# A change to a kernel

A Trainium2 kernel in raw Bass. Each change is traced through the code before it is run; then its result is given, and at the end why.

## The inputs

From the reference program:

~~~python
D_MODEL = 2048
BATCH = 1
SEQ = 256
DEPTH = 1
PLE_DIM = 256
D_MIX = D_MODEL
MLSTM_HEADS = 4
MLSTM_HEAD_DIM = (D_MIX // 2) // MLSTM_HEADS
MLSTM_WIDTH = MLSTM_HEADS * MLSTM_HEAD_DIM
MLSTM_CHUNK = 64
FOX_HEADS = 8
FOX_HEAD_DIM = (D_MIX - MLSTM_WIDTH) // FOX_HEADS
FOX_WIDTH = FOX_HEADS * FOX_HEAD_DIM
FOX_BLOCK = 128
D_FF = ((8 * D_MODEL // 3 + 255) // 256) * 256
CONV_WIDTH = 3
EPS = 1e-6
IN_SIZES = (MLSTM_WIDTH, MLSTM_WIDTH, MLSTM_WIDTH, MLSTM_WIDTH, MLSTM_HEADS, MLSTM_HEADS,
            FOX_WIDTH, FOX_WIDTH, FOX_WIDTH, FOX_HEADS)
IN_TOTAL = sum(IN_SIZES)
D_MIX_2 = D_MODEL
CONV_W = D_MIX_2 // 2
CONV_GROUPS = 16
GLA_HEADS = 4
GLA_DV = D_MIX_2 - CONV_W
HEAD_V = GLA_DV // GLA_HEADS
GLA_DK = GLA_DV // 2
HEAD_K = GLA_DK // GLA_HEADS
GATE_RANK = 16
GATE_TAU = 16
CHUNK = 64
CONV_K = 3
D_FF_2 = 5632
D_IN = 3 * CONV_W + 2 * GLA_DK + 2 * GLA_DV + GATE_RANK
_drawn_inputs = setup_inputs
def setup_inputs(seed=0):
    out = dict(first_inputs(seed))
    for name, value in second_inputs(seed + 1).items():
        if name != "x":
            out[name + "_2"] = value
    return out
def setup_inputs(seed=0):
    import zlib
    import numpy as np
    out = dict(_drawn_inputs(seed))
    spreads = {}
    factors = {'mlstm_out_g': 7.127,
     'fox_q_g': 8.0,
     'fox_k_g': 8.0,
     'ffn_norm_g': 3.949,
     'conv_b': 5.588,
     'ple_norm_g': 200.0,
     'b_mod_2': 4.752,
     'mix_pre_w_2': 12.787,
     'mix_post_w_2': 42.672,
     'gate_w2_2': 3.214,
     'gate_b_2': 200.0,
     'gla_norm_w_2': 200.0,
     'ffn_pre_w_2': 19.517,
     'ffn_post_w_2': 43.632}
    for name, (base, spread) in spreads.items():
        noise = np.random.default_rng([zlib.crc32(name.encode()), seed]).standard_normal(out[name].shape)
        drawn = base * np.exp(spread * noise) if base else spread * noise
        out[name] = __import__('jax').numpy.asarray(drawn.astype(out[name].dtype))
    for name, factor in factors.items():
        out[name] = (out[name] * factor).astype(out[name].dtype)
    return out
~~~

## The kernel

This version passes the check below. Parts that the changes do not touch are left out, as marked.

~~~python
from concourse import bass, mybir
F32 = mybir.dt.float32
F32R = mybir.dt.float32r
I32 = mybir.dt.int32
ALU = mybir.AluOpType
ACT = mybir.ActivationFunctionType
AX_X = mybir.AxisListType.X
P = 128
T = 256
D = 2048
KC = D // P
EPS = 1e-6
STRIP = 512
NB = STRIP // P
GK = 2
# ... lines 16 to 24 left out
MOD_HALVES = D // MOD_IN
# ... lines 26 to 28 left out
NORM_CHUNKS = (2, 2, 4, 4, 4)
# ... lines 30 to 43 left out
class Layer:
# ... lines 45 to 51 left out
        self.g0, self.n0, self.h0 = Layer.count_g, Layer.count_n, Layer.count_h
# ... lines 53 to 73 left out
    def mod_tiles(self, i, s, j):
        if self.mod is None:
            return ()
        if not self.unrolled:
            half = self.per_pair // 2
# ... lines 79 to 92 left out
    def end(self):
# ... lines 94 to 115 left out
class Steps:
    def __init__(self, eng, sem):
        self.eng, self.sem, self.n, self.i, self.per = eng, sem, 0, None, 0
    def mark(self, ins):
        ins.then_inc(self.sem, 1)
        self.n += 1
    def wait(self):
        self.eng.wait_ge(self.sem, self.n if self.i is None else self.i * self.per + (self.n - self.first * self.per))
    def do(self, ins):
        self.mark(ins)
        self.wait()
# ... lines 127 to 135 left out
def for_pairs(eng, layer, body, steps=None, per=0, peel=False):
# ... lines 137 to 148 left out
def two_block_kernel(nc, a, out):
    layers = plan_layers()
# ... lines 151 to 189 left out
    def sb(name, shape, dt=F32, over=None, skip=0):
        size = 4
        for n in shape[1:]:
            size *= n
        if over is None:
            offset = at[0]
            at[0] += -(-size // 32) * 32
        else:
            offset = place[over] + skip
        place[name] = offset
        return nc.alloc_sbuf_tensor_at(name, shape, dt, offset=offset)
# ... lines 201 to 205 left out
    xr = sb("xr", [P, 2, D])
# ... lines 207 to 215 left out
    mod_part = sb("mod_part", [P, MOD_HALVES, 6 * KC])
    mod_w = sb("mod_w", [P, MOD_RING, MOD_IN])
    c_row = sb("c_row", [P, D])
    conv_tmp = sb("conv_tmp", [P, NB, T], over="mod_w")
    ident = sb("ident", [P, P])
    ones = sb("ones", [P, P])
    causal = sb("causal", [P, P])
    causalT = sb("causalT", [P, P])
    up1_rstd = sb("up1_rstd", [P, T], over="causal")
    half = sb("half", [P, NB, T])
    act_out = sb("act_out", [P, NB, T])
# ... lines 227 to 233 stand in the diff
        return mix[:, :, :].rearrange("p b t -> p (b t)")[:, blk * T:blk * T + n]
    xn = mixcols(40, 2 * D).rearrange("p (t d) -> p t d", t=2)
    shifted = mix[:, 0:16, :]
    sig = mixcols(16, 2 * D).rearrange("p (t d) -> p t d", t=2)
    z1 = mixcols(16, 2 * D).rearrange("p (t d) -> p t d", t=2)
    p_rows = mixcols(12, 512).rearrange("p (t d) -> p t d", t=2)
    in1_diag = mixcols(56, T).rearrange("p (t n) -> p t n", t=2)
# ... lines 241 to 247 stand in the diff
        return stat[:, m, 0:8].rearrange("p (t k) -> p t k", k=4)[:, :, k0:k1]
    def mean_part(m):
        return stat[:, m, 8:10]
    def deviation(m, t=None):
        return stat[:, m, 10:12] if t is None else stat[:, m, 10 + t:11 + t]
    def rstd_of(m, t=None):
        return stat[:, m, 12:14] if t is None else stat[:, m, 12 + t:13 + t]
    def strip_cols(k):
        return slice(k * STRIP, (k + 1) * STRIP)
    OUTER = [(t, slice(h * (D // 2), (h + 1) * (D // 2))) for t in range(2) for h in range(2)]
    OUTER_LAST = OUTER[0:2] + [(1, strip_cols(k)) for k in range(4)]
# ... lines 259 to 272 left out
    evac_done = sem("evac_done")
    mod_full = [sem(f"mod_full{i}") for i in range(MOD_RING)]
    mod_used = sem("mod_used")
    names = """gain_loaded par_loaded c_loaded gate_loaded gate2_loaded p_loaded gw2_loaded consts cleared pad2_zeroed masks_made
        x_turned cact_made row_sq y_sq var_made std_made hn_hi x_ready
        diag_made rstd_spread rstd_copied xn_made xn_turned row_half gate_rstd gate_vec_made gate_vec_stored gain_row_loaded gain_row_0_loaded
        gate_hi gate_lo gate_ps gate_half gate_sum gate_ln gates_ready y_hi
        m_scores m_arg m_masked m_exp m_weighed m_num m_floor m_h m_sq m_ss m_var m_std m_og m_y
        f_sq f_var f_std f_scaled f_cols f_queries f_normed cols_turned cols_made
# ... lines 282 to 288 stand in the diff
    FOX_SQUARES = {(0, 3): ((0, 0, 0), (0, 0, 1)), (0, 4): ((0, 1, 0), (0, 1, 1)),
                   (2, 7): ((1, 0, 0),), (3, 0): ((1, 0, 1),), (3, 1): ((1, 1, 0),), (3, 4): ((1, 1, 1),)}
    FOX_NORM = {1: 0, 4: 1}
    FOX_PAIR = {2: 0, 3: 1, 5: 2, 6: 3}
    MLSTM = {7: 0, 8: 1, 10: 2, 11: 3}
    MLSTM_NORM = {8: 0, 9: 1, 11: 2}
    GLA_DECAY = {2: 0, 4: 1, 6: 2, 8: 3}
# ... lines 296 to 325 left out
    g_sq, g_sd, g_one = mix[:, 76:78, :], mix[:, 78, :], mix[:, 84, :]
    g_cum = mix[:, 72:76, :]
    g_log = mix[:, 76:80, :]
    g_qk = mix[:, 60:68, :]
# ... lines 330 to 343 left out
    shift_m, scale_m, gate_m, shift_f, scale_f, gate_f = (modT[:, k * KC:(k + 1) * KC] for k in range(6))
# ... lines 345 to 347 left out
    with block as block:
# ... lines 349 to 354 left out
            def stream(name):
                layer = layers[name]
                def pair(i):
                    for s in range(2):
                        for j in range(layer.G):
                            slot = layer.slot_int(i, s, j) if layer.unrolled else layer.slot(s, j)
                            if name == "in1a" and s == 0 and j in (0, 2, RING):
                                for k in {0: (0,), 2: (1,), RING: (2, 3)}[j]:
                                    load_x(k)
                            sp.wait_ge(lo_made, layer.group(i, s, j) + 1)
                            sp.dma_start(w_raw[:, slot, :, :], source[name](i, s, j)).then_inc(w_full[slot], 16)
                for_pairs(sp, layer, pair)
# ... lines 367 to 374 left out
        def _(pool):
# ... lines 376 to 397 left out
            pool.dma_start(c_row[:, :], a["c_2"].broadcast_to([P, D])).then_inc(S["c_loaded"], 16)
# ... lines 399 to 406 left out
            pool.wait_ge(evac_done, 2 + layers["down1"].end)
            pool.dma_start(g_raw2, a["gates_2"]).then_inc(S["gate2_loaded"], 16)
            pool.dma_start(gate_w2, a["gate_w2_2"][0]).then_inc(S["gw2_loaded"], 16)
            pool.wait_ge(evac_done, 2 + layers["in2"].n0 + 1)
# ... lines 411 to 423 left out
            pool.wait_ge(evac_done, 2 + layers["up2"].end)
# ... lines 425 to 427 left out
        def _(act):
            steps = Steps(act, S["act_step"])
            tally = Tally()
            def wait(name, by=1):
                act.wait_ge(S[name], tally.next(name, by))
            def split_hi(layer, i, s, j):
# ... lines 434 to 442 left out
                nc.scalar.activation(w_hi[:, slot, :, :], w_raw[:, slot, :, :], ACT.Copy).then_inc(hi_made, 1)
            def copy_half(layer, i, s):
# ... lines 445 to 448 left out
                nc.scalar.activation(half[:, :, :], PS[:, st:st + NB, T:2 * T], ACT.Copy).then_inc(half_made, 1)
            def stream(name, piece=None, side=None, evac=None, opening=None):
                layer = layers[name]
                def pair(i, first=False):
                    for s in range(2):
                        for j in range(layer.G):
                            if layer.lead > 1 and layer.last_strip(i, s):
                                if j == layer.G - layer.lead:
                                    evac(layer, i, s, 0)
                                if j == layer.G - 1:
                                    evac(layer, i, s, 1)
                            elif j == layer.G - 1:
                                if not layer.in_rows(i, s):
                                    copy_half(layer, i, s)
                                elif evac:
                                    evac(layer, i, s, None)
                            if not (layer.late and layer.from_end(i, s, j) == 1):
                                split_hi(layer, i, s, j)
                            if opening and s == 0 and (first or layer.unrolled and i == 0):
                                opening(j)
                            if piece and (s or not first):
                                piece(layer, i if s else i - 1, 1 - s, j)
                            if side:
                                side(2 * i + s, j)
                for_pairs(act, layer, pair, peel=piece is not None)
            def all_out(name):
                act.wait_ge(evac_done, 2 + layers[name].end)
            def row_squares(m, k, out=square_out):
                for t in range(2):
                    ins = nc.scalar.activation(out[:, t, :], xr[:, t, strip_cols(k)], ACT.Square, accum_out=part(m, t, k))
                ins.then_inc(S["row_sq"], 1)
            def half_squares(m, t, k, src, made, out=square_out):
                nc.scalar.activation(out[:, t, :], src, ACT.Square, accum_out=part(m, t, k)).then_inc(S[made], 1)
            def post_squares(m, half):
                def evac(layer, i, s, half_strip):
                    k = 2 * i + s
                    bank = 4 * ((layer.n0 + s) % 2)
                    for t in range(2) if half_strip is None else (half_strip,):
                        if half_strip == 0:
                            act.wait_ge(S["row_half"], half)
                        else:
                            act.wait_ge(w_used, layer.group(i, s, layer.G - 1) + 1 + RING)
                        half_squares(m, t, k, PS[:, bank + t, :], "y_sq")
# ... lines 492 to 501 stand in the diff
            def preload(func):
                steps.wait()
                steps.mark(nc.scalar.activation(table_of[:, :], ones[:, 0:1], func))
            def squares_beside(name, m):
                def side(n, j):
                    if n and j == 2:
                        act.wait_ge(evac_done, layers[name].n0 + n + 2)
                        row_squares(m, n - 1)
                return side
            def std(m, t=None):
                wait("var_made")
                nc.scalar.activation(deviation(m, t), deviation(m, t), ACT.Sqrt).then_inc(S["std_made"], 1)
            def norm_hi(name, gain, shift, q):
                c0, n = sum(NORM_CHUNKS[:q]), NORM_CHUNKS[q]
                wait("xn_turned")
                turned = norm_turned(name, q)
                for b in range(n):
                    c = c0 + b
                    to = xs[:, c, 0:T] if q < NORM_WHOLE else shifted[:, c, :]
                    ins = nc.scalar.activation(to, turned[:, b, :], ACT.Identity, scale=gain[:, c:c + 1], bias=shift[:, c:c + 1])
                if q >= NORM_WHOLE:
# ... lines 523 to 531 stand in the diff
                    if j < 2:
                        norm_hi(name, gain, shift, 3 + j)
                return opening
            def scaled_hi(src, gain, k, at=int):
                for b in range(NB):
                    c = NB * k + b
                    ins = nc.scalar.activation(xs[:, at(c), 0:T], src[:, b, :], ACT.Copy, scale=par[:, PCOL[gain] + c:PCOL[gain] + c + 1])
                ins.then_inc(S["hn_hi"], 1)
            def gate_hi(raw, n):
                for k in range(4):
                    nc.scalar.activation(g_hi[:, 4 * k:4 * k + 4, 0:n], raw[:, 4 * k:4 * k + 4, :], ACT.Copy)\
                        .then_inc(S["gate_hi"], 1)
            def gate_half(ps, n):
                wait("gate_ps")
                nc.scalar.activation(act_out[0:n, 0, :], PS[0:n, ps + 3, T:2 * T], ACT.Copy).then_inc(S["gate_half"], 1)
# ... lines 547 to 553 left out
            for k in range(2):
                x_hi(k)
                for slot in (2 * k, 2 * k + 1):
                    act.wait_ge(w_full[slot], 16)
                    act.wait_ge(w_used, slot + 1)
                    nc.scalar.activation(w_hi[:, slot, :, :], w_raw[:, slot, :, :], ACT.Copy).then_inc(hi_made, 1)
            def in1_norm(n, j):
                if (n, j) in ((0, 0), (0, 2)):
                    x_hi(2 + j // 2)
                if (n, j) in ((0, 1), (0, 3)):
# ... lines 564 to 567 left out
                    ins.then_inc(S["row_sq"], 1)
# ... lines 569 to 586 left out
            def split_upper(c, blk, x=xs):
                nc.scalar.activation(x[:, c:c + 4, 0:T], mix[:, blk:blk + 4, :], ACT.Copy).then_inc(S["y_hi"], 1)
# ... lines 589 to 605 left out
            def mixers1(n, j):
# ... lines 607 to 616 left out
                if n in FOX_NORM and j == 2:
                    q0 = 32 + NB * FOX_NORM[n]
                    wait("f_cols")
                    nc.scalar.activation(mix[:, q0:q0 + NB, :], turned_in(ps, 2), ACT.Copy).then_inc(S["f_queries"], 1)
                if n in FOX_PAIR:
# ... lines 622 to 626 left out
                    if j == 5:
                        for e in range(2):
                            wait("f_turned")
                            nc.scalar.activation(fox_lT(h + e), PS[:, ps + e, 0:3 * P], ACT.Copy).then_inc(S["f_copied"], 1)
# ... lines 631 to 634 left out
                if n in MLSTM:
# ... lines 636 to 648 left out
                    if j == 6:
                        wait("m_h")
                        nc.scalar.activation(m_sq, mix[:, 2 * h:2 * h + 2, :], ACT.Square).then_inc(S["m_sq"], 1)
                for f, e, t in FOX_SQUARES.get((n, j), ()):
                    act.wait_ge(evac_done, 2 + layers["in1b"].n0 + 3 * f + e - 1)
                    for b in range(NB):
                        c = 2 * NB * t + NB * e + b
                        ins = nc.scalar.activation(fox_sq[:, c * P:(c + 1) * P], fox_rows(e, f, t, b), ACT.Square,
                                                   accum_out=fox_ss[:, c:c + 1])
# ... lines 658 to 697 left out
            def hidden(func, at, base):
                def piece(layer, i, s, j):
# ... lines 700 to 702 left out
                    if s == 1 and j == at:
                        act.wait_ge(S["h2_made"], i + (base + 1))
                        nc.scalar.activation(hs[:, bass.ds(i * NB, NB), 0:T], half[:, :, :], ACT.Copy).then_inc(S["h2_hi"], 1)
                return piece
            def down_side(up, piece):
                def side(n, j):
# ... lines 709 to 725 left out
            def gate_out(first):
                def evac(layer, i, s, _):
# ... lines 728 to 747 left out
            def store_gain(name, n, k):
                wait("gain_turned")
                nc.scalar.activation(gain_turned[:, :], PS[0:KC, spare(name, n) + 2, 0:P], ACT.Copy).then_inc(S["gain_copied"], 1)
                wait("gain_copied")
                act.dma_start(gate_rows[k].rearrange("(c p) -> c p", p=P), gain_turned[:, :]).then_inc(S["gate_vec_stored"], 16)
            def load_gain(name, n, k):
                act.wait_ge(S["gate_vec_stored"], 16 * (k + 1))
                act.wait_ge(evac_done, 2 + layers[name].n0 + n)
                act.dma_start(gain_row, gate_rows[k:k + 1, strip_cols(n)].broadcast_to([P, STRIP])).then_inc(S["gain_row_loaded"], 16)
# ... lines 757 to 778 left out
            def mixers2(n, j):
# ... lines 780 to 782 left out
                if (n, j) == (1, 4):
                    wait("g_pre", GH)
# ... lines 785 to 787 left out
                if (n, j) == (1, 6):
                    nc.scalar.activation(g_log, g_log, ACT.Ln, bias=1.0).then_inc(S["g_ln"], 1)
                if n in GLA_DECAY and j == gla_first(n) + 2:
                    wait("g_arg")
                    nc.scalar.activation(g_qk, g_qk, ACT.Exp, scale=1.0 / GATE_TAU).then_inc(S["g_decay"], 1)
                if n in GLA_NORM and j == 3:
                    wait("g_var")
                    nc.scalar.activation(g_sd, g_sd, ACT.Sqrt).then_inc(S["g_std"], 1)
                if n in GLA_HEAD and j == 5:
                    h = GLA_HEAD[n]
                    wait("g_out")
                    nc.scalar.activation(g_sq.rearrange("p b t -> p (b t)"), PS[:, ps + 1, :], ACT.Square).then_inc(S["g_sq"], 1)
                    nc.scalar.activation(mixcols(48 + 2 * h, 2 * T), PS[:, ps + 1, :], ACT.Copy).then_inc(S["g_o"], 1)
                if n == 11 and j in (1, 2):
                    wait("c_y")
                    split_upper(0, NB * (j - 1), cf[j - 1])
                if (n, j) == (11, 3):
                    act.wait_ge(evac_done, layers["in2"].n0 + n + 2)
                    nc.scalar.activation(mix[:, 40:44, :], mix[:, 40:44, :], ACT.Silu).then_inc(S["r_silu"], 1)
                if (n, j) == (11, 4):
                    store_gain("in2", 11, 0)
            stream("in2", side=mixers2, opening=in2_opening)
            act.wait_ge(w_used, RING + layers["in2"].end_g)
            wait("g_y")
            split_upper(8, 48)
            all_out("in2")
            nc.scalar.activation(mix[:, 44:48, :], mix[:, 44:48, :], ACT.Silu).then_inc(S["r_silu"], 1)
            wait("g_y")
            split_upper(12, 52)
            def out2_side(n, j):
                if j == 2:
# ... lines 819 to 831 stand in the diff
            def down2_beside(n, j):
                down2_side(n, j)
                if (n, j) == (1, 13):
                    store_gain("down2", 1, 1)
                if n and j == layers["down2"].G - 8:
                    load_gain("down2", n, 1)
                if (n, j) == (1, layers["down2"].G - 7):
                    act.dma_start(gain_row_0, gate_rows[1:2, strip_cols(0)].broadcast_to([P, STRIP])).then_inc(S["gain_row_0_loaded"], 16)
                if (n, j) == (1, 1):
                    preload(ACT.Sqrt)
            stream("down2", side=down2_beside, evac=post_squares(POSTF, 3))
        @block.vector
        def _(dve):
# ... lines 845 to 847 left out
            def wait(name, by=1):
                dve.wait_ge(S[name], tally.next(name, by))
            def mod_tile(layer, i, m):
# ... lines 851 to 853 left out
                V.scalar_tensor_tensor(w, w, 1.0, c, ALU.mult, ALU.mult,
                                       accum_out=mod_part[:, m % MOD_HALVES, bass.ds(block, 1)]).then_inc(mod_used, 1)
# ... lines 856 to 869 left out
            def stream(name, evac, per=0, piece=None, side=None, opening=None, early=None):
                layer = layers[name]
                def pair(i, first=False):
                    for s in range(2):
                        for j in range(layer.G):
                            ps = PS[:, 4 * ((layer.n0 + s) % 2):4 * ((layer.n0 + s) % 2) + NB, :]
                            if layer.lead > 1 and layer.last_strip(i, s):
                                if j == layer.G - layer.lead:
                                    evac(layer, i, s, ps, 0)
                                if j == layer.G - 1:
                                    evac(layer, i, s, ps, 1)
                            elif j == layer.G - 1 and evac:
                                if not layer.in_rows(i, s):
                                    dve.wait_ge(half_made, layer.halved(i, s))
                                evac(layer, i, s, ps, None)
                            if not (layer.late and layer.from_end(i, s, j) <= 2):
                                split_lo(layer, i, s, j)
                            if opening and s == 0 and (first or layer.unrolled and i == 0):
                                opening(j)
                            if early:
                                early(2 * i + s, j)
                            for m in layer.mod_tiles(i, s, j):
                                mod_tile(layer, i, m)
                            if piece and (s or not first):
                                piece(layer, i if s else i - 1, 1 - s, j)
                            if side:
                                side(2 * i + s, j)
                for_pairs(dve, layer, pair, steps, per, peel=piece is not None)
# ... lines 898 to 901 left out
            def strip_used(layer, i, s):
                dve.wait_ge(w_used, layer.group(i, s, layer.G - 1) + 1 + RING)
            def every_block(row):
                return row.rearrange("p (b t) -> p b t", b=1).broadcast_to([P, NB, T])
            def to_listed(strips, rstd=None):
                def evac(layer, i, s, ps, _):
# ... lines 908 to 917 left out
                    elif rstd is None:
                        V.tensor_tensor(mix[:, blk:blk + NB, :], ps[:, :, 0:T], half[:, :, :], ALU.add).then_inc(evac_done, 1)
# ... lines 920 to 924 left out
            def to_rows(layer, i, s, ps, _):
                x = xr[:, :, strip_cols(2 * i + s)]
                strip_used(layer, i, s)
                V.tensor_tensor(x, x, ps[:, 0:2, :], ALU.add).then_inc(evac_done, 1)
            def early_mean(m):
                steps.do(V.tensor_reduce(mean_part(m), parts(m, 0, 3), AX_X, ALU.add))
                steps.do(V.tensor_scalar(mean_part(m), mean_part(m), 1.0 / D, EPS, ALU.mult, ALU.add))
            def last_mean(m, t=None):
                if t is None:
                    last, mean = parts(m, 3, 4)[:, :, 0], mean_part(m)
                else:
                    last, mean = part(m, t, 3), stat[:, m, 8 + t:9 + t]
                V.scalar_tensor_tensor(deviation(m, t), last, 1.0 / D, mean, ALU.mult, ALU.add).then_inc(S["var_made"], 1)
            def whole_mean(m, n):
                steps.do(V.tensor_reduce(mean_part(m), parts(m, 0, n), AX_X, ALU.add))
                V.tensor_scalar(deviation(m), mean_part(m), 1.0 / D, EPS, ALU.mult, ALU.add).then_inc(S["var_made"], 1)
# ... lines 941 to 948 stand in the diff
                    ins.then_inc(S["xn_made"], 1)
                def lo(q):
                    c0, n = sum(NORM_CHUNKS[:q]), NORM_CHUNKS[q]
                    turned = norm_turned(name, q)
                    wait("hn_hi")
                    if q >= NORM_WHOLE:
                        V.tensor_tensor(xs[:, c0:c0 + n, T:2 * T], shifted[:, c0:c0 + n, :], xs[:, c0:c0 + n, 0:T].bitcast(F32),
                                        ALU.subtract).then_inc(S["x_ready"], 1)
                        return
                    for b in range(n):
                        ins = V.tensor_scalar(shifted[:, c0 + b, :], xs[:, c0 + b, 0:T].bitcast(F32), shift[:, c0 + b:c0 + b + 1], None,
                                              ALU.subtract)
                    steps.do(ins)
                    for b in range(n):
                        c = c0 + b
# ... lines 964 to 970 stand in the diff
                scale(3)
                lo(1)
                late_lo(after, 2)
                scale(4)
                lo(2)
                late_lo(after, 1)
                def opening(j):
                    if j < 2:
                        lo(3 + j)
                return opening
# ... lines 981 to 1009 left out
            def in1_norm(n, j):
                if (n, j) in ((0, 0), (0, 2)):
                    scaled_lo(x_turned(2 + j // 2), "mix_norm_g", 2 + j // 2)
                if (n, j) == (0, 3):
                    wait("row_sq", 2)
# ... lines 1015 to 1024 left out
                if (n, j) == (1, 3):
# ... lines 1026 to 1031 left out
                    V.tensor_scalar(g, g, par[0:GATES, N_PAR:N_PAR + 1], None, ALU.add).then_inc(S["gate_sum"], 1)
# ... lines 1033 to 1071 left out
            def mlstm_var(ps):
                wait("m_ss")
                V.tensor_scalar(m_sd, PS[:, ps + 3, 0:T], 1.0 / MD, EPS, ALU.mult, ALU.add).then_inc(S["m_var"], 1)
# ... lines 1075 to 1085 left out
            def mixers1(n, j):
                ps = spare("in1b", n)
                if n in FOX_SUMS and j == 5:
                    wait("f_sq", 4)
                    V.tensor_scalar(fox_rstd, fox_ss, 1.0 / FD, EPS, ALU.mult, ALU.add).then_inc(S["f_var"], 1)
# ... lines 1091 to 1215 left out
            def down_side(up, piece):
                def side(n, j):
# ... lines 1218 to 1243 left out
            def to_embed(first):
                def evac(layer, i, s, ps, _):
# ... lines 1246 to 1300 left out
            def gla_merge(h, l, ps):
                bank, c0 = gla_place(l)
                if l == 0:
                    V.tensor_copy(g_sc[:, P:2 * P], PS[:, ps, 0:P]).then_inc(S["g_merged"], 1)
                    return
                mask = masks[:, l - 1:l, :] if l < 8 else ident[:, :].rearrange("p (k n) -> p k n", k=1)
                dve.wait_ge(S["g_merged"], 9 * h + l)
                V.copy_predicated(g_sc.rearrange("p (k n) -> p k n", n=P)[:, 0:3:2, :], mask.bitcast(I32).broadcast_to([P, 2, P]),
                                  PS[:, ps + bank, c0:c0 + T].rearrange("p (k n) -> p k n", n=P)).then_inc(S["g_merged"], 1)
            def gla_gate(f):
                wait("r_silu")
                o = mix[:, 48 + NB * f:52 + NB * f, :]
                V.tensor_tensor(o, o, mix[:, 40 + NB * f:44 + NB * f, :], ALU.mult).then_inc(S["g_y"], 1)
            def mixers2(n, j):
# ... lines 1315 to 1318 left out
                if (n, j) == (1, 4):
                    gb = pcols("gate_b_2", GH)
                    wait("g_lr")
                    for h in range(GH):
                        V.tensor_scalar(g_cum[:, h, :], PS[:, ps + 1 + h // 2, (h % 2) * T:(h % 2 + 1) * T], gb[:, h:h + 1], None,
                                        ALU.add).then_inc(S["g_pre"], 1)
                    steps.mark(V.memset(g_one, 1.0))
                if (n, j) == (1, 7):
                    wait("g_pre", GH)
                    wait("g_ln")
# ... lines 1329 to 1333 left out
                if (n, j) == (1, 3):
                    dve.wait_ge(evac_done, layers["in2"].n0 + n + 2)
# ... lines 1336 to 1338 left out
                if n in GLA_DECAY and 0 <= j - gla_first(n) - 3 < 2:
                    if j == gla_first(n) + 3:
                        dve.wait_ge(evac_done, layers["in2"].n0 + n + 2)
                    gla_decayed(GLA_DECAY[n], j - gla_first(n) - 3)
                if n in GLA_HEAD and j in (1, 3):
# ... lines 1344 to 1348 left out
                    wait("g_score")
                    for l in range(4) if j == 1 else range(4, 9):
                        gla_merge(h, l, ps)
                if n in GLA_NORM and j == 2:
                    wait("g_ss")
                    V.tensor_scalar(g_sd, PS[:, ps + 3, 0:T], 1.0 / GDV, EPS, ALU.mult, ALU.add).then_inc(S["g_var"], 1)
                if n in GLA_NORM and j == 5:
                    wait("g_std")
# ... lines 1357 to 1361 left out
                if n in CONV_HALF:
                    c0 = NB * CONV_HALF[n]
                    u, y, cw = mix[:, 8 + c0:12 + c0, :], mix[:, 16 + c0:20 + c0, :], pcols("conv_w_2", 24)
                    if j == 4:
                        dve.wait_ge(evac_done, layers["in2"].n0 + n + 2)
# ... lines 1367 to 1376 left out
                if n == 10 and j in (3, 4):
                    b = NB * (j - 3)
                    dve.wait_ge(evac_done, layers["in2"].n0 + n + 2)
                    V.tensor_tensor(mix[:, b:b + NB, :], mix[:, b:b + NB, :], mix[:, 16 + b:16 + b + NB, :], ALU.mult)\
                        .then_inc(S["c_y"], 1)
# ... lines 1382 to 1389 left out
            def over_tokens(row):
                return row.rearrange("p (b n) -> p b n", b=1).broadcast_to([P, 2, STRIP])
            def to_post(m, z, made, pieces):
                def outer(t):
                    for at_t, c in pieces:
                        if at_t == t:
                            V.scalar_tensor_tensor(xr[:, t, c], z[:, t, c], rstd_of(m, t), xr[:, t, c], ALU.mult, ALU.add)\
                                .then_inc(S[made], 1)
                def evac(layer, i, s, ps, t):
                    k = 2 * i + s
                    c = strip_cols(k)
                    if t is None and m == POSTF and k == 0:
                        wait("y_sq", 2)
                        V.tensor_copy(z[:, :, c], ps[:, 0:2, :]).then_inc(evac_done, 1)
                        return
                    if t is None:
                        wait("gain_row_loaded", 16)
                        wait("y_sq", 2)
                        V.tensor_tensor(z[:, :, c], ps[:, 0:2, :], over_tokens(gain_row), ALU.mult).then_inc(evac_done, 1)
                        if k == 2:
                            early_mean(m)
                        return
                    if t == 0:
                        wait("gain_row_loaded", 16)
                    wait("y_sq")
                    last_mean(m, t)
                    ins = V.tensor_tensor(z[:, t, c], ps[:, t, :], gain_row, ALU.mult)
                    if t == 0:
                        steps.mark(ins)
                    else:
                        ins.then_inc(evac_done, 1)
                    rstd(m, t)
# ... lines 1422 to 1432 stand in the diff
                if j == 0:
                    conv_params("ffn_conv_w_2", i * NB + s * FB, 3, 2 * FB)
                if j < 2 or (j == 2 and s == 1):
                    steps.do(conv(half, dst, j))
                elif j == 2:
                    conv(half, dst, j).then_inc(evac_done, 1)
# ... lines 1439 to 1444 left out
            def down2_beside(n, j):
# ... lines 1446 to 1450 left out
                if (n, j) == (2, 1):
                    wait("gain_row_0_loaded", 16)
                    dve.wait_ge(evac_done, 2 + layers["down2"].n0 + 1)
# ... lines 1454 to 1457 left out
        def _(pe):
            tally = Tally()
            M = nc.tensor.matmul
            def wait(name, by=1):
                pe.wait_ge(S[name], tally.next(name, by))
            def all_out(name):
                pe.wait_ge(evac_done, 2 + layers[name].end)
            operands_before = {"in1a": 0, "in2": 3 * (KC // NB),
                               "up2": 3 * (KC // NB) + len(NORM_CHUNKS)}
            def stream(name, x, ready=None, first=None, chunks=(4, 4, 4, 4), side=None, norm=False, opening=None):
                layer = layers[name]
                last_k = layer.G * GK - 1
                def pair(i, turn=False):
                    for s in range(2):
# ... lines 1472 to 1475 left out
                        for j in range(layer.G):
# ... lines 1477 to 1489 left out
                            def rows_half(t, j):
                                slot = layer.slot_int(i, s, j)
                                for k in range(GK):
# ... lines 1493 to 1495 left out
                                    begin, end = (j, k) == (0, 0), (j, k) == (layer.G - 1, GK - 1)
# ... lines 1497 to 1515 left out
                            elif layer.in_rows(i, s):
# ... lines 1517 to 1519 left out
                                elif j == layer.G - layer.lead:
# ... lines 1521 to 1523 left out
                                    ins.then_inc(S["row_half"], 1)
                                ins = rows_half(1, j)
                            if not layer.in_rows(i, s):
                                cs = [GK * j + k for k in range(GK)]
                                begin, end = j == 0, j == layer.G - 1
# ... lines 1529 to 1562 left out
                                turn_normed(name, 2 + j)
                            if opening and turn and s == 0:
                                opening(j)
                            if side:
                                side(2 * i + s, j)
                for_pairs(pe, layer, pair, peel=norm or opening is not None)
            def blocks_of(tile):
# ... lines 1570 to 1575 stand in the diff
                        ins = nc.tensor.transpose(turned[:, b, t * P:(t + 1) * P], xn[:, t, (c0 + b) * P:(c0 + b + 1) * P], ident[:, :])
                ins.then_inc(S["xn_turned"], 1)
            def keep_running(name, n):
                pe.wait_ge(evac_done, layers[name].n0 + 1)
                for _ in range(n):
                    M(PS[:, 4 * (layers[name].n0 % 2) + 1, 0:P], ones[:, :], ident[:, :], start=True, stop=True)
            def turn_strip(name, n, k):
# ... lines 1583 to 1588 left out
            def turn_gain(name, n, gain):
                wait("gate_vec_made")
                nc.tensor.transpose(PS[0:KC, spare(name, n) + 2, 0:P], gain, ident[:, :]).then_inc(S["gain_turned"], 1)
# ... lines 1592 to 1624 left out
            def in1_norm(n, j):
# ... lines 1626 to 1635 left out
                if (n, j) == (1, 2):
                    pe.wait_ge(evac_done, layers["in1a"].n0 + 3)
# ... lines 1638 to 1671 left out
            def mixers1(n, j):
                ps = spare("in1b", n)
                if j == 1:
                    pe.wait_ge(evac_done, layers["in1b"].n0 + n + 2)
# ... lines 1676 to 1729 left out
            def mixers1_end(n, j):
                if (n, j) == (0, layers["out1"].G - 1):
                    pe.wait_ge(S["m_var"], MH)
                if n and j == 3:
                    pe.wait_ge(evac_done, layers["out1"].n0 + n + 2)
# ... lines 1735 to 1750 left out
            def after_up(up, n, j):
                if n == 0 and GK * (j + 1) == FB - NB:
                    pe.wait_ge(evac_done, 2 + layers[up].end)
            def down1_side(n, j):
                after_up("up1", n, j)
                if n and j == 3:
                    pe.wait_ge(evac_done, layers["down1"].n0 + n + 2)
# ... lines 1758 to 1779 left out
            def mixers2(n, j):
                ps = spare("in2", n)
                if j == 1:
                    pe.wait_ge(evac_done, layers["in2"].n0 + n + 2)
                if (n, j) == (1, 1):
                    gate_block(ps, GATES2)
                if (n, j) == (1, 4):
# ... lines 1787 to 1791 left out
                    ins.then_inc(S["g_lr"], 1)
                if n in GLA_HEAD and j in (1, 3):
                    h = GLA_HEAD[n]
                    if j == 1:
                        wait("g_qk")
                    else:
                        pe.wait_ge(S["g_merged"], 9 * h + 4)
# ... lines 1799 to 1807 left out
                    ins.then_inc(S["g_score"], 1)
                if n in GLA_HEAD and j == 5:
                    h = GLA_HEAD[n]
                    values = turned_values(32 + NB * (h // 2))
                    wait("g_merged", 9)
# ... lines 1813 to 1815 left out
                    ins.then_inc(S["g_out"], 1)
                if n in GLA_NORM and j == 1:
                    wait("g_sq")
                    for v in range(2):
                        ins = M(PS[:, ps + 3, 0:T], ones[:, :], g_sq[:, v, :], start=(v == 0), stop=(v == 1))
                    ins.then_inc(S["g_ss"], 1)
                if (n, j) == (11, 3):
                    turn_gain("in2", 11, gate_m)
                if j == layers["in2"].G - 1:
                    if n == 11:
                        wait("gain_copied")
                    if n == 1:
                        wait("g_pre", GH)
                    if n in GLA_HEAD:
                        wait("g_o")
                    if n in GLA_NORM:
                        pe.wait_ge(S["g_var"], GLA_NORM[n] + 1)
# ... lines 1833 to 1839 stand in the diff
                if (n, j) == (1, 13):
                    pe.wait_ge(evac_done, 2 + layers["down2"].n0 + 1)
                    turn_gain("down2", 1, gate_f)
                if (n, j) == (1, layers["down2"].G - 1):
                    wait("gain_copied")
            stream("down2", blocks_of(hs), side=down2_side)
_WHOLE = ["x", "p", "w_in", "w_out", "w_up", "w_down", "w_ple_gate", "w_ple_proj", "c_2", "w_in_2", "gate_w2_2", "w_out_2",
# ... lines 1847 to 1879 left out
~~~

## The check

Each version is built for the chip and then run in the instruction-level simulator with its race detector on. The run must end, and the outputs must be finite and agree with the reference within bounds. A version can fail by a data race, a semaphore race, a deadlock, NaN or inf, wrong values, a read of memory that it has not written, or a refusal by the build. The simulator fills memory that was never written with NaN and refuses most reads of bytes that still belong to an earlier tile.

## Change 1, to the kernel above

~~~diff
--- before.py
+++ after.py
@@ -227,7 +227,7 @@
     conv_p = sb("conv_p", [P, 4, NB])
     table_of = sb("table_of", [P, 1])
     fox_qk_g = sb("fox_qk_g", [P, 1])
-    stat = sb("stat", [P, 7, 16])
+    stat = sb("stat", [P, 10, 16])
     gain_turned = sb("gain_turned", [KC, P])
     PS = nc.alloc_psum_tensor("PS", [P, 8, STRIP], F32)
     def mixcols(blk, n):
@@ -241,7 +241,8 @@
     square_out = act_out[:, :, :].rearrange("p (t b) n -> p t (b n)", t=2)
     gain_row = half[:, 2:4, :].rearrange("p a n -> p (a n)")
     gain_row_0 = half[:, 0:2, :].rearrange("p a n -> p (a n)")
-    IN1, FFN1, PLE, MIX2, POST2, FFN2, POSTF = range(7)
+    IN1, FFN1, PLE, MIX2, POST2, FFN2, POSTF, Z_Z, X_Z, X_X = range(10)
+    cross_out = half[:, 0:2, :].rearrange("p a n -> p (a n)")
     def part(m, t, k):
         return stat[:, m, 4 * t + k:4 * t + k + 1]
     def parts(m, k0, k1):
@@ -282,7 +283,7 @@
         gain_turned gain_copied gate_rows_stored neg_F_loaded neg_M_loaded neg_FM_loaded
         f_logits f_max f_exp f_probs f_turned f_copied f_out f_ready
         conv_made gelu_made h2_made h2_hi p_turned p_hi p_ready
-        c_y r_silu g_lr g_pre g_ln g_arg g_decay g_qk g_score g_merged g_out g_sq g_o g_ss g_var g_std g_y
+        z_made z_sq f0_ready x0_scaled c_y r_silu g_lr g_pre g_ln g_arg g_decay g_qk g_score g_merged g_out g_sq g_o g_ss g_var g_std g_y
         embedded mixed res_made stored dve_step act_step""".split()
     S = {n: sem(n) for n in names}
     FOX_SUMS = {0: 0, 3: 1}
@@ -492,10 +493,6 @@
                         if half_strip is not None:
                             std(m, t)
                 return evac
-            def outer_squares(m, k):
-                wait("mixed")
-                t, c = OUTER[k]
-                nc.scalar.activation(xn[:, t, c], xr[:, t, c], ACT.Square, accum_out=part(m, t, k % 2)).then_inc(S["row_sq"], 1)
             def late_hi(name):
                 layer = layers[name]
                 split_hi(layer, layer.pairs - 1, 1, layer.G - 1)
@@ -523,9 +520,11 @@
                     steps.do(ins)
                     ins = nc.scalar.activation(xs[:, c0:c0 + n, 0:T], shifted[:, c0:c0 + n, :], ACT.Copy)
                 ins.then_inc(S["hn_hi"], 1)
-            def norm_start(name, gain, shift, after):
+            def norm_start(name, gain, shift, after, between=None):
                 norm_hi(name, gain, shift, 0)
                 norm_hi(name, gain, shift, 1)
+                if between:
+                    between()
                 late_hi(after)
                 norm_hi(name, gain, shift, 2)
                 def opening(j):
@@ -819,13 +818,31 @@
                     load_gain("out2", n, 0)
                 if (n, j) == (2, 1):
                     preload(ACT.Sqrt)
-                if (n, j) == (3, 5):
-                    outer_squares(FFN2, 0)
-            stream("out2", side=out2_side, evac=post_squares(POST2, 2))
-            for k in range(1, 4):
-                outer_squares(FFN2, k)
-            std(FFN2)
-            up2_opening = norm_start("up2", scale_f, shift_f, "out2")
+                if n and j == 3:
+                    act.wait_ge(evac_done, 2 + layers["out2"].n0 + n)
+                    for t in range(2):
+                        ins = nc.scalar.activation(xn[:, t, strip_cols(n - 1)], z1[:, t, strip_cols(n - 1)], ACT.Square,
+                                                   accum_out=part(Z_Z, t, n - 1))
+                    ins.then_inc(S["z_sq"], 1)
+            y_squares = post_squares(POST2, 2)
+            def scale_first(k):
+                nc.scalar.activation(xn[:, 0, strip_cols(k)], xr[:, 0, strip_cols(k)], ACT.Copy, scale=rstd_of(FFN2, 0))\
+                    .then_inc(S["x0_scaled"], 1)
+            def out2_squares(layer, i, s, t):
+                y_squares(layer, i, s, t)
+                if t is None:
+                    return
+                wait("z_made")
+                half_squares(Z_Z, t, 3, z1[:, t, strip_cols(3)], "z_sq", xn[:, :, strip_cols(3)])
+                std(FFN2, t)
+                if t == 0:
+                    wait("f0_ready")
+                    for k in range(2):
+                        scale_first(k)
+                else:
+                    scale_first(2)
+            stream("out2", side=out2_side, evac=out2_squares)
+            up2_opening = norm_start("up2", scale_f, shift_f, "out2", between=lambda: scale_first(3))
             up2_piece = hidden(ACT.Silu, 4, layers["up1"].pairs)
             stream("up2", piece=up2_piece, opening=up2_opening)
             down2_side = down_side("up2", up2_piece)
@@ -941,8 +958,11 @@
             def rstd(m, t=None):
                 wait("std_made")
                 steps.do(V.reciprocal(rstd_of(m, t), deviation(m, t)))
-            def norm_start(name, gain, shift, after):
+            def norm_start(name, gain, shift, after, scale_with=None):
                 def scale(q):
+                    if scale_with:
+                        scale_with(q)
+                        return
                     c, n = sum(NORM_CHUNKS[:q]), NORM_CHUNKS[q]
                     for t in range(2):
                         ins = V.tensor_scalar(xn[:, t, c * P:(c + n) * P], xr[:, t, c * P:(c + n) * P], rstd_of(m, t), None, ALU.mult)
@@ -964,7 +984,7 @@
                         ins = V.scalar_tensor_tensor(xs[:, c, T:2 * T], turned[:, b, :], gain[:, c:c + 1], shifted[:, c, :],
                                                      ALU.mult, ALU.subtract)
                     ins.then_inc(S["x_ready"], 1)
-                m = {"in2": MIX2, "up2": FFN2}[name]
+                m = MIX2
                 for q in range(3):
                     scale(q)
                 lo(0)
@@ -1422,11 +1442,77 @@
                     dve.wait_ge(evac_done, 2 + layer.n0 + k + t)
                     outer(t)
                 return evac
-            stream("out2", to_post(POST2, z1, "mixed", OUTER))
-            wait("row_sq", 4)
-            whole_mean(FFN2, 2)
-            rstd(FFN2)
-            up2_opening = norm_start("up2", scale_f, shift_f, "out2")
+            def chunk_cols(q):
+                c, n = sum(NORM_CHUNKS[:q]), NORM_CHUNKS[q]
+                return slice(c * P, (c + n) * P)
+            def add_post(t, c):
+                steps.do(V.scalar_tensor_tensor(xr[:, t, c], z1[:, t, c], rstd_of(POST2, t), xr[:, t, c], ALU.mult, ALU.add))
+            def cross_sum(t, k):
+                c = strip_cols(k)
+                return V.scalar_tensor_tensor(cross_out, z1[:, t, c], 1.0, xr[:, t, c], ALU.mult, ALU.mult, accum_out=part(X_Z, t, k))
+            def squares_early():
+                wait("z_sq", 3)
+                steps.do(V.tensor_reduce(mean_part(Z_Z), parts(Z_Z, 0, 3), AX_X, ALU.add))
+                steps.mark(V.tensor_scalar(mean_part(Z_Z), mean_part(Z_Z), 1.0 / D, None, ALU.mult))
+                steps.do(V.tensor_reduce(mean_part(X_Z), parts(X_Z, 0, 3), AX_X, ALU.add))
+                steps.mark(V.tensor_scalar(mean_part(X_Z), mean_part(X_Z), 2.0 / D, None, ALU.mult))
+                steps.do(V.tensor_reduce(mean_part(X_X), parts(MIX2, 0, 4), AX_X, ALU.add))
+                steps.do(V.tensor_scalar(mean_part(X_X), mean_part(X_X), 1.0 / D, EPS, ALU.mult, ALU.add))
+            def sum_var(t):
+                r = rstd_of(POST2, t)
+                zz, xz, xx = (stat[:, m, 8 + t:9 + t] for m in (Z_Z, X_Z, X_X))
+                steps.mark(V.scalar_tensor_tensor(xz, part(X_Z, t, 3), 2.0 / D, xz, ALU.mult, ALU.add))
+                wait("z_sq")
+                steps.do(V.scalar_tensor_tensor(zz, part(Z_Z, t, 3), 1.0 / D, zz, ALU.mult, ALU.add))
+                steps.do(V.scalar_tensor_tensor(xz, zz, r, xz, ALU.mult, ALU.add))
+                steps.do(V.scalar_tensor_tensor(xx, xz, r, xx, ALU.mult, ALU.add))
+                V.tensor_scalar(deviation(FFN2, t), xx, EPS, None, ALU.max).then_inc(S["var_made"], 1)
+            def to_mixed(layer, i, s, ps, t):
+                k = 2 * i + s
+                c = strip_cols(k)
+                if t is None:
+                    wait("gain_row_loaded", 16)
+                    wait("y_sq", 2)
+                    V.tensor_tensor(z1[:, :, c], ps[:, 0:2, :], over_tokens(gain_row), ALU.mult).then_inc(evac_done, 1)
+                    dve.wait_ge(evac_done, 2 + layer.n0 + k + 1)
+                    for u in range(2):
+                        steps.do(cross_sum(u, k))
+                    if k == 2:
+                        early_mean(POST2)
+                    return
+                if t == 0:
+                    wait("gain_row_loaded", 16)
+                wait("y_sq")
+                last_mean(POST2, t)
+                V.tensor_tensor(z1[:, t, c], ps[:, t, :], gain_row, ALU.mult).then_inc(S["z_made"], 1)
+                rstd(POST2, t)
+                wait("z_made")
+                if t == 0:
+                    steps.mark(cross_sum(t, k))
+                else:
+                    cross_sum(t, k).then_inc(evac_done, 1)
+                    dve.wait_ge(evac_done, 2 + layer.end)
+                if t == 0:
+                    add_post(0, slice(0, D // 2))
+                    sum_var(0)
+                    add_post(0, slice(D // 2, D))
+                    wait("std_made")
+                    V.reciprocal(rstd_of(FFN2, 0), deviation(FFN2, 0)).then_inc(S["f0_ready"], 1)
+                else:
+                    add_post(1, chunk_cols(0))
+                    sum_var(1)
+                    add_post(1, chunk_cols(1))
+                    rstd(FFN2, 1)
+            def out2_side(n, j):
+                if (n, j) == (3, 3):
+                    squares_early()
+            def up2_scale(q):
+                if q > 1:
+                    add_post(1, chunk_cols(q))
+                V.tensor_scalar(xn[:, 1, chunk_cols(q)], xr[:, 1, chunk_cols(q)], rstd_of(FFN2, 1), None, ALU.mult)\
+                    .then_inc(S["xn_made"], 1)
+            stream("out2", to_mixed, side=out2_side)
+            up2_opening = norm_start("up2", scale_f, shift_f, "out2", up2_scale)
             def up2_piece(layer, i, s, j):
                 base = layers["up1"].pairs
                 dst = act_out if s == 0 else conv_tmp
@@ -1570,6 +1656,8 @@
                 return lambda c: tile[:, c, :]
             def turn_normed(name, q):
                 wait("xn_made")
+                if name == "up2":
+                    pe.wait_ge(S["x0_scaled"], (1, 1, 2, 3, 4)[q])
                 c0, turned = sum(NORM_CHUNKS[:q]), norm_turned(name, q)
                 for b in range(NORM_CHUNKS[q]):
                     for t in range(2):
@@ -1833,7 +1921,7 @@
             keep_running("in2", 15)
             stream("in2", blocks_of(xs), ready=16, chunks=NORM_CHUNKS, side=mixers2, norm=True)
             stream("out2", lambda c: cf[c // NB][:, c % NB, :] if c < 2 * NB else xs[:, c, :], ready=21)
-            keep_running("up2", 26)
+            keep_running("up2", 14)
             stream("up2", blocks_of(xs), ready=25, chunks=NORM_CHUNKS, norm=True)
             def down2_side(n, j):
                 after_up("up2", n, j)
~~~

### Trace

1. The hunks, in order.
- `stat` grows to `[P, 10, 16]`.
- New rows `Z_Z, X_Z, X_X` = 7, 8, 9; `cross_out` = `half[:, 0:2, :]`.
- New semaphores `z_made z_sq f0_ready x0_scaled`.
- ACT `outer_squares` removed, with its `wait("mixed")` and `row_sq` increments.
- ACT `norm_start` calls `between` after `norm_hi` 1.
- ACT `out2_side` squares `z1` strips into `xn`; `out2_squares` adds `z_sq`, `std(FFN2, t)`, `scale_first`.
- DVE `norm_start` gains `scale_with`; `m = MIX2`.
- DVE `to_mixed`, `sum_var`, `squares_early`, `add_post`, `cross_sum`, `up2_scale` replace `to_post(POST2, ...)`.
- PE `turn_normed` waits on `x0_scaled` for up2.
- `keep_running("up2", 14)` instead of 26.

2. Space and aliases. `stat` adds 192 bytes a partition; the total cannot be formed. `xn` is `mix` blocks 40 to 55, `z1` 16 to 31, `shifted` 0 to 15: disjoint. `cross_out` is `half[:, 0:2]` and `gain_row` is `half[:, 2:4]`. `out2` runs in rows, since its `evac` gets `None`, so `copy_half` does not write `half` there. Earlier ACT writes of `half` precede `half_made` waits on DVE. New operands are fp32 with at most one PSUM input.

3. Arithmetic. mean((x + r·z)²) = xx + r·(2·xz + r·zz). `sum_var` forms `xz` = 2/D·Σxz, `zz` = Σz²/D, then `xz = zz*r + xz`, then `xx = xz*r + xx`, with EPS added in `squares_early`. The floor `ALU.max` with EPS keeps the Sqrt input positive. `X_X` reads `parts(MIX2, 0, 4)`; the lines that fill MIX2 parts are left out. Each `cross_sum(t, 3)` is issued before `add_post(t, ...)`, so x is the old x if the order holds (step 7).

4. Counts. `z_sq`: ACT gives 3 in the side (n = 1, 2, 3 at j = 3) and 2 in `out2_squares`; DVE waits 3, 4, 5. `z_made`: 2 increments, each engine waits 1, 2. `var_made` on DVE: `last_mean(POST2,0)`, `sum_var(0)`, `last_mean(POST2,1)`, `sum_var(1)`; ACT takes std POST2 t0, FFN2 t0, POST2 t1, FFN2 t1, in the same order. `std_made` waits on DVE match. One more pair than before is added on both sides, so the tallies stay aligned. `row_sq` loses 4 increments and 4 waits; `mixed` loses its waits and increments. `evac_done`: three strips plus `cross_sum(1, 3)` make 4, equal to the old count, so `2 + layer.end` is reached by that instruction.

5. Cycle in the last strip? ACT: `y_sq` t0, std, `z_made` 1, `z_sq` 4, std FFN2 t0, `f0_ready`. DVE: `y_sq`, `var_made`, `z_made`, `std_made`, `z_sq` 4, `var_made`, `std_made`, `f0_ready`. Each wait is met by something issued earlier on the other engine. Both engines call `evac(..., 0)` at j = G − lead before that j's split, and `row_half` needs only groups already split; the `to_post` path had the same point of blocking with `rstd`. For t = 1 both call at j = G − 1 with the late splits deferred; the deciding `late_lo` lines are left out. `squares_early` at (3, 3) waits `z_sq` 3, made at ACT (3, 3) after `evac_done` ≥ 2 + n0 + 3, the strip 2 write, already issued. G = 16/2 = 8, so j = 3 precedes G − lead unless lead ≥ 5; lead is left out.

6. Cycle in the norm start? `x0_scaled`: 1, 2 at t0, 3 at t1, 4 in `between`. Chunks are columns 0:256, 256:512, 512:1024, 1024:1536, 1536:2048, strips 0, 0, 1, 2, 3, needing (1, 1, 2, 3, 4). PE turns q = 0, 1 before ACT's `norm_hi` 0, 1; these need 1. q = 4 needs 4, given after `norm_hi` 1. No loop forms.

7. Same-engine order on DVE. The Trainium skill, VectorE: DVE Perf Modes, warns that back-to-back DVE ops do not order a read after a write.
- `cross_sum(u, k)` reads `z1` after `dve.wait_ge(evac_done, 2 + n0 + k + 1)`; both are `steps.do`.
- t = 0: `steps.mark(cross_sum(0, 3))` reads `xr[:,0,1536:2048]`; next `add_post(0, 0:1024)` touches other columns and is `steps.do`, whose wait counts the mark too. So `part(X_Z,0,3)` is complete before `sum_var`, and before `add_post(0, 1024:2048)`.
- In `sum_var` the marked `xz` is covered by the `steps.do` on `zz` before `xz` is read again.
- t = 1: `cross_sum` is waited through `evac_done`. It rewrites `cross_out` after the t0 one finished.
- `early_mean` reads `parts(POST2,0,3)` after `y_sq`.
- `up2_scale`: `add_post` is `steps.do` before the scale reads `xr`; chunks 0 and 1 were added in `to_mixed`; `rstd(FFN2, 1)` is `steps.do`.
- The z-write reads PSUM `ps[:, t]` after `wait("y_sq")`, so it does not meet ACT on that bank.

8. Same-engine order on ACT, writes to `xn`. Side squares write `xn[:, t, strip n−1]`. `scale_first(0)`, `(1)` rewrite `xn[:,0,strips 0,1]` after `wait("f0_ready")`; DVE waited `z_sq` 3 in `squares_early` before that increment, which orders them. `scale_first(2)` is covered likewise. `half_squares(Z_Z, 0, 3)` writes `xn[:,0,strip 3]`; `scale_first(3)` rewrites it after `f0_ready`, which follows DVE's `z_sq` 4. `xn[:,1,strip 3]` is written by DVE at q = 4, after `z_sq` 5 in `sum_var(1)`. `scale_first` reads `xr[:,0]` and `rstd_of(FFN2,0)`; both `add_post(0, ...)` are `steps.do` before the reciprocal that increments `f0_ready`.

9. New early writes of `xn` against other users of blocks 40 to 55. Before, the first write came at (3, 5); now at (1, 3), strip 0 = blocks 40, 41, 48, 49. `gla_gate(0)` reads 40:44 and 48:52, and ACT waited `g_y` before `split_upper(8, 48)`. `split_upper` reads of 48:56 increment `y_hi`; the out2 matmuls of strip 0 consume all of `xs` blocks 8 to 15, and `evac_done` ≥ 2 + n0 + 1 follows them, so DVE's lo split of those blocks is done too. Does PE read `cf[0]`, `cf[1]` from these blocks through strip 3? `cf` is defined in left-out lines; the old write at (3, 5) covered `xn[:,0,0:1024]` (40 to 43) while strip 3 ran, the new ones also reach 44 to 53 early, which cannot be settled from the printed lines.

10. Removed waits. `wait("row_sq", 4)` ordered ACT's `xn` writes before DVE's scale; `z_sq` now does. `wait("mixed")` ordered `xr` updates before ACT reads; `f0_ready` does for t = 0, and ACT no longer reads `xr[:,1]` here. `steps.mark` on the t0 z-write is replaced by `wait("z_made")`. `keep_running` changes only a dummy count, gated by `evac_done` ≥ n0 + 1.

11. Weighing. No certain fault appears; counts match and each new access has a closing wait. The riskiest is `scale_first` rewriting `xn[:,0]` on ACT after the squares, closed by `wait("f0_ready")` behind DVE's `wait("z_sq")`. Open points are the place of `cf`, the MIX2 parts and the per-pair step count of out2, all in left-out lines; a race there is possible, not shown. The forecast is a pass.

Verdict before the run: it passes the check (chance of passing: 77 in 100).

### Result

The version passed the check. It also gave the right result on a Trainium2 chip.

## Why change 1 passed

A near version failed with a data race:

~~~text
PsumBankConflict: PSUM bank conflict (core 0): Activation READ(PS) and the earlier DVE READ(PS) both use PSUM bank 4, partitions 0-31, and nothing orders them: the earlier instruction is DVE instruction #1553 and engine Activation is only synchronized with DVE instructions through #1546.
Prior Instruction I-6095 : DVE TensorTensor wait:S[row_half]>=2 out=[dt.float32@mix_56_set+5632:[[22528, 128], [1, 512]]] in=[dt.float32@PS_set+2048:[[4096, 128], [1, 512]], dt.float32@half_74_set+512:[[1024, 128], [1, 512]]] op=AluOpType.mult  update:S[z_made]++1
[cut]
~~~

From that version to this one:

~~~diff
--- before.py
+++ after.py
@@ -1483,10 +1483,8 @@
                 if t == 0:
                     wait("gain_row_loaded", 16)
-                    dve.wait_ge(S["row_half"], 2)
-                else:
-                    strip_used(layer, i, s)
-                V.tensor_tensor(z1[:, t, c], ps[:, t, :], gain_row, ALU.mult).then_inc(S["z_made"], 1)
                 wait("y_sq")
                 last_mean(POST2, t)
+                V.tensor_tensor(z1[:, t, c], ps[:, t, :], gain_row, ALU.mult).then_inc(S["z_made"], 1)
+                rstd(POST2, t)
                 wait("z_made")
                 if t == 0:
@@ -1495,5 +1493,4 @@
                     cross_sum(t, k).then_inc(evac_done, 1)
                     dve.wait_ge(evac_done, 2 + layer.end)
-                rstd(POST2, t)
                 if t == 0:
                     add_post(0, slice(0, D // 2))
~~~

The most fragile spot is in `to_mixed`, last strip of out2: DVE and ACT both read the same PSUM bank. ACT's `half_squares(m, t, k, PS[:, bank + t, :], "y_sq")` reads it after `act.wait_ge(S["row_half"], half)`. DVE's `V.tensor_tensor(z1[:, t, c], ps[:, t, :], gain_row, ALU.mult)` reads the same bank. The Trainium skill, PSUM — Partial Sum Buffer, says that two engines on one bank and quadrant collide even when both only read.

The line that keeps it right is `wait("y_sq")` ahead of that product. `y_sq` is incremented by the Square itself, so ACT has finished with the bank. It also carries the PE order, because ACT waited on `row_half` or `w_used` first.

The near version issued the product before `wait("y_sq")`; at t = 0 its only wait on the PE was `dve.wait_ge(S["row_half"], 2)`, beside `wait("gain_row_loaded", 16)`. The message shows exactly that instruction: I-6095, `wait:S[row_half]>=2`, update `z_made`, input `PS_set+2048`, which is 4 × 512, bank 4, t = 0. Both engines were released by the same PE increment, with nothing between them. The Activation instruction is cut from the message; the code leaves only the t = 0 Square, since the `std` after it waits on `var_made`, which DVE raises after the product. Message and skill page agree. The chip run gave the right result for this version; no chip run of the near version is shown.

The trace in hindsight. Step 7 decided it: "The z-write reads PSUM `ps[:, t]` after `wait("y_sq")`". Step 11 named `scale_first` as the riskiest access; the near version points to this PSUM read instead. No step that bears on the result is false; step 4's "4 waits" on `row_sq` is one wait for 4, `wait("row_sq", 4)`.

Steps 3, 5, 9 and 11 rested on left-out lines: the MIX2 parts, `lead`, `late_lo`, the place of `cf`, the per-pair step count. Step 2 inferred that out2 runs in rows. The pass settles these for the simulated run: no race on `cf`, no deadlock, and values within bounds, which the chip result also supports for the MIX2 parts.

To carry over. When a new DVE evacuation reads a PSUM bank that ACT also reads, check that a wait ahead of one read follows from the other read's completion, as `wait("y_sq")` does here; both waiting only on the same PE increment leaves the two reads unordered on that bank.
